# A change to a kernel

A Trainium2 kernel in Tile. Each change is traced through the code before it is run; then its result is given, and at the end why.

## The inputs

From the reference program:

~~~python
D_MODEL = 2048
BATCH = 1
SEQ = 256
DEPTH = 1
PLE_DIM = 256
ATTN_HEADS = 16
ATTN_KV_HEADS = 4
ATTN_HEAD_DIM = 64
ATTN_GROUP = ATTN_HEADS // ATTN_KV_HEADS
ATTN_Q_WIDTH = ATTN_HEADS * ATTN_HEAD_DIM
ATTN_KV_WIDTH = ATTN_KV_HEADS * ATTN_HEAD_DIM
WINDOW = 128
ATTN_BLOCK = 128
ROPE_THETA = 10000.0
HGRN_WIDTH = D_MODEL // 2
HGRN_EXPAND = 128
HGRN_HEADS = HGRN_WIDTH // HGRN_EXPAND
HGRN_DK = HGRN_EXPAND
HGRN_DV = HGRN_WIDTH // HGRN_HEADS
HGRN_CHUNK = 64
D_FF = ((8 * D_MODEL + 3 * 256 - 1) // (3 * 256)) * 256
RMS_EPS = 1e-6
IN_SIZES = (ATTN_Q_WIDTH, ATTN_KV_WIDTH, ATTN_KV_WIDTH,
            HGRN_HEADS * HGRN_DK, HGRN_HEADS * HGRN_DK, HGRN_HEADS * HGRN_DV, HGRN_HEADS * HGRN_DV,
            D_MODEL, D_MODEL)
IN_WIDTH = sum(IN_SIZES)
kernel_name = "hybrid_swa_sink_hgrn2_gated_block"
_drawn_inputs = setup_inputs
def setup_inputs(seed: int = 0) -> dict:
    key = jax.random.key(seed)
    ks = jax.random.split(key, 20)
    def dense(k, fan_in, fan_out):
        return jax.random.normal(k, (DEPTH, fan_in, fan_out), jnp.float32) * fan_in ** -0.5
    def gain(k, n):
        return 1.0 + 0.02 * jax.random.normal(k, (DEPTH, n), jnp.float32)
    return {
        "x": jax.random.normal(ks[0], (BATCH, SEQ, D_MODEL), jnp.float32),
        "p": jax.random.normal(ks[1], (DEPTH, BATCH, SEQ, PLE_DIM), jnp.float32),
        "positions": jnp.broadcast_to(jnp.arange(SEQ, dtype=jnp.int32), (BATCH, SEQ)),
        "g_mix_pre": gain(ks[2], D_MODEL),
        "w_in": dense(ks[3], D_MODEL, IN_WIDTH),
        "attn_sinks": jax.random.normal(ks[4], (DEPTH, ATTN_HEADS), jnp.float32),
        "hgrn_lb_logits": 0.5 * jax.random.normal(ks[5], (DEPTH + 1, HGRN_HEADS * HGRN_DK), jnp.float32),
        "hgrn_gnorm": gain(ks[6], HGRN_DV),
        "w_attn_branch": dense(ks[7], ATTN_Q_WIDTH, D_MODEL),
        "w_hgrn_branch": dense(ks[8], HGRN_HEADS * HGRN_DV, D_MODEL),
        "w_out": dense(ks[9], D_MODEL, D_MODEL),
        "g_mix_post": gain(ks[10], D_MODEL),
        "g_ffn_pre": gain(ks[11], D_MODEL),
        "w_gate_up": dense(ks[12], D_MODEL, 2 * D_FF),
        "w_down": dense(ks[13], D_FF, D_MODEL),
        "g_ffn_post": gain(ks[14], D_MODEL),
        "g_ple_pre": gain(ks[15], D_MODEL),
        "w_ple_gate": dense(ks[16], D_MODEL, D_MODEL),
        "w_ple_proj": dense(ks[17], PLE_DIM, D_MODEL),
        "g_ple_post": gain(ks[18], D_MODEL),
    }
def setup_inputs(seed=0):
    import zlib
    import numpy as np
    out = dict(_drawn_inputs(seed))
    spreads = {}
    factors = {'attn_sinks': 3.072,
     'hgrn_gnorm': 3.813,
     'g_mix_post': 3.904,
     'g_ffn_pre': 3.956,
     'g_ffn_post': 18.174,
     'g_ple_pre': 31.549,
     'g_ple_post': 25.215}
    for name, (base, spread) in spreads.items():
        noise = np.random.default_rng([zlib.crc32(name.encode()), seed]).standard_normal(out[name].shape)
        drawn = base * np.exp(spread * noise) if base else spread * noise
        out[name] = __import__('jax').numpy.asarray(drawn.astype(out[name].dtype))
    for name, factor in factors.items():
        out[name] = (out[name] * factor).astype(out[name].dtype)
    return out
~~~

## The kernel

This version passes the check below.

~~~python
import heapq
import math
from functools import partial
from collections import deque
from contextlib import ExitStack
import numpy as np
import concourse.bass as bass
import concourse.tile as tile
from concourse import mybir
from concourse._compat import with_exitstack
F32 = mybir.dt.float32
F32R = mybir.dt.float32r
I32 = mybir.dt.int32
AF = mybir.ActivationFunctionType
ALU = mybir.AluOpType
AX = mybir.AxisListType
P = 128
D = 2048
NB = 512
DFF = 5632
NJ = DFF // NB
NS = 59
EPS = 1e-6
NEG = -1.0e30
RND = 12582912.0
TABLES = (AF.Sigmoid, AF.Silu, AF.Exp, AF.Ln, AF.Sin)
TABLE_LOAD = 1.3
SPLIT, LOADED, PACE = 7, 5, 2.3
EXTRA = 6
LAG = 6
WIDE, SMALL = 0.227, 0.11
LATENCY = 0.2
MIXER = [5, 3, 7, 2, 6, 4, 8, 0, 11, 15, 1, 12, 9, 10, 16, 13, 17, 14, 18]
KGROUPS = [(0, 1), (2, 3), (4, 5), (6, 7), (8, 9, 10)]
def plan_of_weights():
    plan = []
    def add(w, ks, n):
        plan.extend((w, k, n * NB) for k in ks[::2])
    K8, K16 = list(range(8)), list(range(16))
    for n in range(4):
        add("w_ple_proj", [0, 1], n)
    for n in MIXER:
        add("w_in", K16, n)
    for n in range(4):
        add("w_attn_branch", K8, n)
        add("w_hgrn_branch", K8, n)
    for n in range(4):
        add("w_out", K16, n)
    for j in range(NJ):
        add("w_gate_up", K16, j)
        add("w_gate_up", K16, NJ + j)
    for pair in range(2):
        for js in KGROUPS:
            for n in range(2):
                add("w_down", [4 * j + i for j in js for i in range(4)], 2 * pair + n)
    for n in range(4):
        add("w_ple_gate", K16, n)
    return plan
@with_exitstack
def block_kernel(ctx: ExitStack, tc: tile.TileContext, I, out: bass.AP):
    nc = tc.nc
    cst = ctx.enter_context(tc.tile_pool(name="cst", bufs=1))
    slots = ctx.enter_context(tc.tile_pool(name="slots", bufs=1))
    wraw = ctx.enter_context(tc.tile_pool(name="wraw", bufs=LOADED))
    wsplit = ctx.enter_context(tc.tile_pool(name="wsplit", bufs=SPLIT + 1))
    psum = ctx.enter_context(tc.tile_pool(name="psum", bufs=1, space=bass.MemoryType.PSUM))
    clock = [8.0]
    written = {}
    def key(t):
        return getattr(t, "tensor", t).name
    class InOrder:
        def __init__(self, engine, us, per):
            self.engine, self.us, self.per, self.until, self.table = engine, us, per, 0.0, None
        def estimate(self, name, o, a, kw):
            n = 1
            for d in o.shape[1:]:
                n *= d
            table = next((x for x in a if x in TABLES), None)
            us = self.us + self.per * n + (TABLE_LOAD if table not in (None, self.table) else 0.0)
            self.table = table or self.table
            outs = [x for x in (o, kw.get("accum_out")) if x is not None]
            ins = [x for x in (*a, *kw.values()) if hasattr(x, "shape")]
            start = max([clock[0], self.until] + [written.get(key(x), 0.0) for x in outs + ins])
            self.until = start + us
            for x in outs:
                written[key(x)] = self.until + LATENCY
        def __getattr__(self, name):
            f = getattr(self.engine, name)
            def call(o, *a, **kw):
                if name != "dma_start":
                    self.estimate(name, o, a, kw)
                return tc.keep_in_program_order(f(o, *a, **kw))
            return call
    V = InOrder(nc.vector, 0.08, 0.00105)
    A = InOrder(nc.scalar, 0.16, 0.00095)
    G, T, S = InOrder(nc.gpsimd, 0.6, 0.002), InOrder(nc.tensor, 0.0, 0.0), InOrder(nc.sync, 0.0, 0.0)
    T.estimate = lambda name, o, a, kw: written.__setitem__(key(o), clock[0] + 0.3)
    count = [0]
    waiting = []
    def mm(*a, t=SMALL, **kw):
        clock[0] += t
        T.matmul(*a, **kw)
    def transpose(o, i, idn):
        clock[0] += SMALL
        T.transpose(o, i, idn)
    def step(gen):
        to = next(gen, None)
        if to is not None:
            if to is T:
                due = clock[0] + 0.2 + LATENCY
            elif isinstance(to, InOrder):
                due = max(clock[0], to.until) + LATENCY
            elif hasattr(to, "shape"):
                due = max(clock[0], written[key(to)])
            else:
                due = clock[0] + to
            count[0] += 1
            heapq.heappush(waiting, (due, count[0], gen))
    def chain(gen):
        step(gen)
    def pump():
        while waiting and waiting[0][0] <= clock[0]:
            step(heapq.heappop(waiting)[2])
    def hurry(done):
        while not done():
            step(heapq.heappop(waiting)[2])
    def nm(s):
        count[0] += 1
        return f"{s}_{count[0]}"
    free_slots, owner = deque(range(NS)), {}
    def slot(s, shape=(P, NB), dt=F32):
        i = free_slots.popleft()
        t = slots.tile(list(shape), dt, tag=f"s{i}", name=nm(s))
        owner[id(t)] = i, t
        return t
    def free(*tiles):
        for t in tiles:
            free_slots.append(owner.pop(id(t))[0])
    def small(s, n=1):
        return cst.tile([P, n], F32, tag=nm(s), name=nm(s))
    banks, bank_of = deque(range(8)), {}
    def bank(s):
        i = banks.popleft()
        t = psum.tile([P, NB], F32, tag=f"b{i}", name=nm(s))
        bank_of[id(t)] = i, t
        return t
    def drop(ps):
        banks.append(bank_of.pop(id(ps))[0])
    def acc():
        hurry(lambda: banks)
        return bank("acc")
    def misc():
        while len(banks) < 3:
            yield 0.3
        return bank("misc")
    def act(o, i, f, **kw):
        return A.activation(o, i, f, **kw)
    def tt(o, a, b, op):
        return V.tensor_tensor(o, a, b, op)
    def ts(o, a, s1, op0, s2=None, op1=None):
        if op1 is None:
            return V.tensor_scalar(o, a, s1, None, op0)
        return V.tensor_scalar(o, a, s1, s2, op0, op1)
    def stt(o, a, s, b, op0, op1):
        return V.scalar_tensor_tensor(o, a, s, b, op0, op1)
    def heads(t, d=P):
        return t.rearrange("p (h d) -> p h d", d=d)
    def cols(h, d=P):
        return slice(h * d, (h + 1) * d)
    D2 = {n: I[n].rearrange("o k n -> (o k) n") for n in (
        "w_in", "w_attn_branch", "w_hgrn_branch", "w_out", "w_gate_up", "w_down", "w_ple_proj", "w_ple_gate")}
    plan, loaded, ready, held, depth, paced = plan_of_weights(), deque(), deque(), [0], [2], [0.0]
    plan.reverse()
    in_pool, calm = deque(), [False]
    def load_pair():
        w, k, col = plan.pop()
        raw = wraw.tile([P, 2, NB], F32, tag="raw", name=nm("raw"))
        S.dma_start(raw, D2[w][k * P:(k + 2) * P, col:col + NB].rearrange("(c p) n -> p c n", p=P))
        loaded.append((w, k, col, raw))
    def split_pair():
        w, k, col, raw = loaded.popleft()
        if len(in_pool) < SPLIT + 1:
            hi = wsplit.tile([P, 2, NB], F32R, tag="wh", name=nm("wh"))
            lo = wsplit.tile([P, 2, NB], F32R, tag="wl", name=nm("wl"))
            act(hi, raw, AF.Copy)
            tt(lo, raw, hi.bitcast(F32), ALU.subtract)
            parts, done = [(hi[:, j, :], lo[:, j, :]) for j in range(2)], in_pool.popleft
            in_pool.append(k)
        else:
            parts = [(slot("wh", dt=F32R), slot("wl", dt=F32R)) for j in range(2)]
            for j in range(2):
                act(parts[j][0], raw[:, j, :], AF.Copy)
            for j in range(2):
                tt(parts[j][1], raw[:, j, :], parts[j][0].bitcast(F32), ALU.subtract)
            done = partial(free, *parts[0], *parts[1])
        ready.append(((w, k, col), parts, done))
    def prefetch():
        while loaded and (len(ready) < 2 or (
                not calm[0] and len(ready) + held[0] < depth[0] and clock[0] > paced[0])):
            paced[0] = max(paced[0], clock[0] - PACE) + PACE
            split_pair()
            if plan:
                load_pair()
    def terms(ps, lhs, k, parts, start, stop):
        xh, xl = lhs(k)
        wh, wl = parts
        mm(ps, xh, wh, t=WIDE, start=start, stop=False)
        mm(ps, xl, wh, t=WIDE, start=False, stop=False)
        mm(ps, xh, wl, t=WIDE, start=False, stop=stop)
    def stream(pss, lhs, w, ks, col, start=True, stop=True, lag=0, evac=None, last=False):
        n = len(ks) // 2
        pairs = {}
        def use(c, i):
            k = ks[2 * i]
            for j in range(2):
                terms(pss[c], lhs[c], k + j, pairs[i][0][j], start and i == 0 and j == 0,
                      stop and i == n - 1 and j == 1)
                if j == 0:
                    pump()
            if evac and i == n - 1:
                evac(c, pss[c])
        for i in range(n + lag):
            if lag and i in (lag, n):
                calm[0] = i == n and last
            if i < n:
                what, *pairs[i] = ready.popleft()
                assert what == (w, ks[2 * i], col), (what, w, ks[2 * i], col)
                held[0] += 1
                use(0, i)
                prefetch()
                pump()
            if i >= lag:
                use(1, i - lag)
                pairs[i - lag][1]()
                held[0] -= 1
                prefetch()
                pump()
    def block(w, ks, col, lhs, evac, lag=0, last=False):
        stream([acc(), acc()], lhs, w, ks, col, lag=lag, evac=evac, last=last)
    def lookup(groups):
        def there(g):
            return g in groups if isinstance(groups, dict) else len(groups) > g and groups[g] is not None
        def f(k):
            hurry(lambda: there(k // 4))
            hi, lo = groups[k // 4]
            return hi[:, k % 4, :], lo[:, k % 4, :]
        f.groups = groups
        return f
    def free_groups(groups):
        for pair in groups:
            free(*pair)
    junk = cst.tile([P, NB], mybir.dt.bfloat16, name="junk")
    table_row = cst.tile([1, 8], F32, name="table_row")
    def table(f):
        act(table_row, mhalf[:1], f)
    def square_sum(o, src, n=NB):
        act(junk[:, :n], src, AF.Square, accum_out=o)
    def transpose4(src):
        ps = yield from misc()
        for i in range(4):
            transpose(ps[:, cols(i)], src[:, cols(i)], ident)
        return ps
    def split(src, to, at):
        hi = slot("hi", (P, 4, P), F32R)
        lo = slot("lo", (P, 4, P), F32R)
        hf = hi.rearrange("p c t -> p (c t)")
        act(hf, src, AF.Copy)
        yield A
        tt(lo.rearrange("p c t -> p (c t)"), src, hf.bitcast(F32), ALU.subtract)
        to[at] = hi, lo
    def rstd(ss, n, width, m=1):
        t = ss
        if n > 1:
            t = small("ms", m)
            V.tensor_reduce(t, ss[:, :n], AX.X, ALU.add)
        u = small("mse", m)
        ts(u, t[:, :m], 1.0 / width, ALU.mult, EPS, ALU.add)
        r = small("rstd", m)
        G.tensor_tensor(r, u, mhalf[:, :m], ALU.pow)
        return r
    class Normed:
        def __init__(self, gcol0):
            self.gcol0, self.groups, self.ss, self.squared, self.r = gcol0, [None] * 4, small("ss", 4), 0, None
        def square(self, g, xt):
            self.squared += 1
            square_sum(self.ss[:, g:g + 1], xt)
        def hi(self, g, ps):
            c0 = self.gcol0 + 4 * g
            gain = [gcol[:, c0 + i:c0 + i + 1] for i in range(4)]
            hi = slot("hi", (P, 4, P), F32R)
            for i in range(4):
                act(hi[:, i, :], ps[:, cols(i)], AF.Copy, scale=gain[i])
            def lo():
                t = slot("lo", (P, 4, P), F32R)
                for i in range(4):
                    stt(t[:, i, :], ps[:, cols(i)], gain[i], hi[:, i, :].bitcast(F32), ALU.mult, ALU.subtract)
                drop(ps)
                self.groups[g] = hi, t
            return lo
        def add(self, g, xt):
            ps = yield from transpose4(xt)
            yield T
            lo = self.hi(g, ps)
            yield A
            lo()
        def ready(self):
            while self.r is None or clock[0] < self.due:
                yield 0.3
        def done(self):
            hurry(lambda: self.squared == 4)
            return rstd(self.ss, 4, D)
    x2 = I["x"].rearrange("o (c p) d -> (o c) p d", p=P)
    dram = ctx.enter_context(tc.tile_pool(name="dram", bufs=1, space=bass.MemoryType.DRAM))
    def load_x(c, g):
        t = slot("x")
        S.dma_start(t, x2[c, :, g * NB:(g + 1) * NB])
        return t
    ident = cst.tile([P, P], F32, name="ident")
    S.dma_start(ident, I["c_ident"])
    p2 = I["p"].rearrange("l o (c p) d -> p (l o c) d", p=P)
    pin = slot("pin")
    S.dma_start(pin.rearrange("p (c d) -> p c d", c=2), p2)
    xin = [[], []]
    for n, then_x in ((1, 1), (2, 1), (2, 2)):
        for _ in range(n):
            load_pair()
        for _ in range(then_x):
            for c in range(2):
                xin[c].append(load_x(c, len(xin[c])))
    gcol = cst.tile([P, 64], F32, name="gcol")
    mhalf = cst.tile([P, 8], F32, name="mhalf")
    V.memset(mhalf, -0.5)
    ones = cst.tile([P, P], F32, name="ones")
    V.memset(ones, 1.0)
    def gain_columns(names, at):
        row = slot("grow")
        n = 0
        for name in names:
            src = I[name].rearrange("o (c p) -> (o c) p", p=P)
            (A if at == 0 else G).dma_start(row[n:n + src.shape[0], :P], src)
            n += src.shape[0]
        if at:
            yield 10.0
        else:
            act(mhalf[:, 7:8], mhalf[:, 0:1], AF.Copy)
        ps = yield from misc()
        transpose(ps[:, :n], row[:n, :P], ident[:n, :n])
        V.tensor_copy(gcol[:, at:at + n], ps[:, :n])
        drop(ps)
        free(row)
    chain(gain_columns(["g_mix_pre"], 0))
    pT = {}
    def transpose_p():
        ps = yield from transpose4(pin)
        yield from split(ps, pT, 0)
        drop(ps)
        free(pin)
    chain(transpose_p())
    hurry(lambda: 0 in pT)
    lrow = slot("lrow")
    G.dma_start(lrow[:8, :256].rearrange("p (l d) -> p l d", d=P),
                I["hgrn_lb_logits"].rearrange("l (c p) -> c l p", p=P))
    ctri = slot("ctri")
    G.dma_start(ctri[:, :288], I["c_tri"])
    tri, stri, invf = ctri[:, 0:P], ctri[:, P:2 * P], ctri[:, 256:288]
    cmask = slot("cmask")
    G.dma_start(cmask[:, :320], I["c_lmask"])
    amask = slot("amask")
    G.dma_start(amask[:, :256], I["c_amask"])
    sinks = amask[:, 256:272]
    G.dma_start(sinks, I["attn_sinks"].rearrange("o h -> (o h)").partition_broadcast(P))
    posi = cst.tile([P, 2], I32, name="posi")
    G.dma_start(posi, I["positions"].rearrange("o (c p) -> p (o c)", p=P))
    lbs, oml = [slot("lb"), slot("lb")], [slot("oml"), slot("oml")]
    def lower_bounds():
        l0, l1, lm = lrow[:8, 0:P], lrow[:8, P:256], lrow[:8, 256:384]
        tt(lm, l0, l1, ALU.max)
        tt(l0, l0, lm, ALU.subtract)
        tt(l1, l1, lm, ALU.subtract)
        yield V
        act(lrow[:8, 0:256], lrow[:8, 0:256], AF.Exp)
        yield A
        tt(lm, l0, l1, ALU.add)
        V.reciprocal(lm, lm)
        tt(l0, l0, lm, ALU.mult)
        yield V
        lbd = dram.tile([8, P], F32, name="lbd")
        G.dma_start(lbd, l0)
        for g in range(2):
            G.dma_start(lbs[g], lbd[4 * g:4 * g + 4, :].rearrange("c p -> (c p)").partition_broadcast(P))
        free(lrow)
        yield 12.0
        for g in range(2):
            ts(oml[g], lbs[g], -1.0, ALU.mult, 1.0, ALU.add)
    K16 = list(range(16))
    projd = [[dram.tile([P, NB], F32, name=nm("projd")) for _ in range(4)] for _ in range(2)]
    norms = [Normed(0), Normed(0)]
    def p_lookup(c):
        return lambda k: (pT[0][0][:, 2 * c + k, :], pT[0][1][:, 2 * c + k, :])
    def add_xg(g):
        for c in range(2):
            chain(norms[c].add(g, xin[c][g]))
    def squares_x():
        for g in range(4):
            for c in range(2):
                yield A
                norms[c].square(g, xin[c][g])
                free(xin[c][g])
    def ev_p(n):
        def f(c, ps):
            t = slot("proj")
            act(t, ps, AF.Copy) if c == 0 else V.tensor_copy(t, ps)
            drop(ps)
            G.dma_start(projd[c][n], t)
            free(t)
        return f
    prefetch()
    for n in range(4):
        stream([acc(), acc()], [p_lookup(0), p_lookup(1)], "w_ple_proj", [0, 1], n * NB, evac=ev_p(n))
        if n in (0, 2):
            add_xg(n // 2)
    free(*pT[0])
    hT = [lookup(n.groups) for n in norms]
    first = [acc(), acc()]
    for g in range(4):
        for h in range(2):
            stream(first, hT, "w_in", [4 * g + 2 * h, 4 * g + 2 * h + 1], 5 * NB, g + h == 0, g + h == 4)
            if g in (1, 2) and h == 0:
                add_xg(g + 1)
        if g == 0:
            chain(lower_bounds())
        if g == 2:
            chain(squares_x())
        depth[0] += 1
    r1 = [n.done() for n in norms]
    rope = [{}, {}]
    def rotary_tables():
        n = 64
        posf = small("posf", 2)
        V.tensor_copy(posf, posi)
        work = slot("rot")
        used = [0]
        def tmp():
            used[0] += n
            return work[:, used[0] - n:used[0]]
        def rint(o, a, s):
            ts(o, a, s, ALU.mult, RND, ALU.add)
            ts(o, o, RND, ALU.subtract)
        two_pi = 2.0 * math.pi
        def parts(v):
            hi = math.floor(v * 512.0) / 512.0
            return hi, v - hi
        m2a, m2b = parts(2.0 ** 20 % two_pi)
        m1a, m1b = parts(2.0 ** 10 % two_pi)
        pa, pb = parts(two_pi)
        ang = tmp()
        for c in range(2):
            ts(ang[:, 32 * c:32 * c + 32], invf, posf[:, c:c + 1], ALU.mult)
        k2, k1, s, q, u = (tmp() for _ in range(5))
        yield 1.0
        rint(k2, ang, 2.0 ** -20)
        stt(ang, k2, -2.0 ** 20, ang, ALU.mult, ALU.add)
        rint(k1, ang, 2.0 ** -10)
        stt(ang, k1, -2.0 ** 10, ang, ALU.mult, ALU.add)
        ts(s, k1, m1a, ALU.mult)
        stt(s, k2, m2a, s, ALU.mult, ALU.add)
        yield 1.0
        tt(q, s, ang, ALU.add)
        rint(q, q, 1.0 / two_pi)
        stt(s, q, -pa, s, ALU.mult, ALU.add)
        tt(s, s, ang, ALU.add)
        ts(u, k1, m1b, ALU.mult)
        stt(u, k2, m2b, u, ALU.mult, ALU.add)
        stt(u, q, -pb, u, ALU.mult, ALU.add)
        tt(s, s, u, ALU.add)
        yield 1.0
        rint(q, s, 1.0 / two_pi)
        stt(s, q, -pa, s, ALU.mult, ALU.add)
        stt(s, q, -pb, s, ALU.mult, ALU.add)
        yield 1.0
        stt(u, s, -1.0, s, ALU.mult, ALU.max)
        ts(k1, s, 0.0, ALU.is_ge, 2.0, ALU.mult)
        ts(k1, k1, -1.0, ALU.add)
        ts(k2, u, -1.0, ALU.mult, math.pi, ALU.add)
        tt(k2, k2, u, ALU.min)
        ts(u, u, -1.0, ALU.mult, math.pi / 2, ALU.add)
        yield V
        act(u, u, AF.Sin)
        act(k2, k2, AF.Sin)
        yield 3.0
        tt(k2, k2, k1, ALU.mult)
        for c in range(2):
            t = slot("rope")
            at = 0
            for name, extra in (("k", 1.0), ("q", 0.125)):
                cr, sr, nr = (t[:, at + 32 * i:at + 32 * i + 32] for i in range(3))
                at += 96
                ts(cr, u[:, 32 * c:32 * c + 32], r1[c], ALU.mult, extra, ALU.mult)
                ts(sr, k2[:, 32 * c:32 * c + 32], r1[c], ALU.mult, extra, ALU.mult)
                ts(nr, sr, -1.0, ALU.mult)
                rope[c][name] = cr, sr, nr
            rope[c]["tile"] = t
            yield 1.0
        free(work)
    LN2 = math.log(2.0)
    BIG = 2.0 ** 80
    hg_lf, hg_k, hg_q, hg_v, hg_o = {}, {}, {}, {}, {}
    neg_r, r_q = [small("neg_r"), small("neg_r")], [small("r_q"), small("r_q")]
    for c in range(2):
        ts(neg_r[c], r1[c], -1.0, ALU.mult)
        ts(r_q[c], r1[c], 128.0 ** -0.5, ALU.mult)
    def evac_hf(g):
        def f(c, ps):
            s1, k, t = slot("f"), slot("k"), slot("t")
            act(s1, ps, AF.Sigmoid, scale=r1[c])
            act(k, ps, AF.Sigmoid, scale=neg_r[c])
            drop(ps)
            yield A
            tt(k, k, oml[g], ALU.mult)
            tt(s1, s1, oml[g], ALU.mult)
            tt(s1, s1, lbs[g], ALU.add)
            yield V
            ts(t, s1, 2.0 ** -40, ALU.is_lt, BIG, ALU.mult)
            stt(s1, t, 1.0, s1, ALU.add, ALU.mult)
            yield V
            act(s1, s1, AF.Ln)
            yield A
            stt(s1, t, -80.0 * LN2 / BIG, s1, ALU.mult, ALU.add)
            free(t)
            hg_lf[c, g], hg_k[c, g] = s1, k
            if c == 1:
                free(lbs[g], oml[g])
        return lambda c, ps: chain(f(c, ps))
    def evac_hq(g):
        def f(c, ps):
            q = slot("q")
            act(q, ps, AF.Sigmoid, scale=r1[c])
            yield A
            stt(q, ps, r_q[c], q, ALU.mult, ALU.mult)
            drop(ps)
            hg_q[c, g] = q
        return lambda c, ps: chain(f(c, ps))
    def evac_hi(g):
        def f(c, ps):
            v = slot("v")
            act(v, ps, AF.Copy, scale=r1[c])
            drop(ps)
            hg_v[c, g] = v
        return f
    scT = [slot("scT"), slot("scT")]
    for t in scT:
        G.memset(t, 0.0)
    hstate = {}
    yhT = [[None, None], [None, None]]
    def hgrn_core(c, g):
        while not all((c, g) in d for d in (hg_lf, hg_k, hg_q, hg_v)):
            yield 1.0
        yield V
        lf, k, q, v = hg_lf.pop((c, g)), hg_k.pop((c, g)), hg_q.pop((c, g)), hg_v.pop((c, g))
        sc = scT[c]
        ps = yield from misc()
        for h in range(4):
            mm(ps[:, cols(h)], lf[:, cols(h)], tri, start=True, stop=True)
        bT, qT, kT = slot("bT"), slot("qT"), slot("kT")
        yield T
        act(bT, ps, AF.Copy)
        drop(ps)
        ps = yield from transpose4(q)
        yield T
        act(qT, ps, AF.Copy)
        drop(ps)
        ps = yield from transpose4(k)
        yield T
        act(kT, ps, AF.Copy)
        drop(ps)
        xs = [slot("xx"), slot("xx")]
        def factors(lev):
            w = 1 << lev
            n = 256 // w
            def blk(t):
                return t.rearrange("p (n two w) -> p n two w", two=2, w=w)
            b, qv, kv = blk(bT), blk(qT), blk(kT)
            xx = xs[lev % 2]
            if lev == 0:
                e = xx[:, :256].rearrange("p (n w) -> p n w", w=1)
                tt(e, b[:, :, 1, :], b[:, :, 0, :], ALU.subtract)
                yield V
                act(e, e, AF.Exp)
                yield A
                tt(e, e, qv[:, :, 1, :], ALU.mult)
                tt(e, e, kv[:, :, 0, :], ALU.mult)
                return
            mid = b[:, :, 0, w - 1:w].broadcast_to([P, n, w])
            if lev < 5:
                el, er = blk(xx)[:, :, 0, :], blk(xx)[:, :, 1, :]
            else:
                el, er = (xx[:, cols(i, 256)].rearrange("p (n w) -> p n w", w=w) for i in range(2))
            tt(er, b[:, :, 1, :], mid, ALU.subtract)
            tt(el, mid, b[:, :, 0, :], ALU.subtract)
            yield V
            act(xx, xx, AF.Exp)
            yield A
            tt(er, er, qv[:, :, 1, :], ALU.mult)
            tt(el, el, kv[:, :, 0, :], ALU.mult)
        def scores(lev):
            w = 1 << lev
            nb = 64 // w
            def blk(t):
                return t.rearrange("p (n two w) -> p n two w", two=2, w=w)
            def right(t):
                return t.rearrange("p (h n two w) -> p h n two w", h=4, two=2, w=w)[:, :, :, 1, :]
            xx = xs[lev % 2]
            ps = yield from misc()
            if lev == 0:
                mm(ps[:, :256], ones, xx[:, :256], start=True, stop=True)
            else:
                for h in range(4):
                    if lev < 5:
                        xh = xx[:, cols(h)]
                        mm(ps[:, cols(h, 64)], xh, blk(xh)[:, :, 1, :], t=0.2, start=True, stop=True)
                    else:
                        mm(ps[:64, cols(h, 64)], xx[:, cols(h, 64)], xx[:, cols(4 + h, 64)],
                           start=True, stop=True)
            pv = ps[:, :256].rearrange("p (h t) -> p h t", h=4)
            if lev < 5:
                V.copy_predicated(
                    right(sc),
                    cmask[:, cols(lev, 64)].rearrange("p (n w) -> p n w", w=w).unsqueeze(1)
                    .broadcast_to([P, 4, nb, w]).bitcast(I32),
                    pv.rearrange("p h (n w) -> p h n w", w=w))
            elif lev == 5:
                V.tensor_copy(heads(sc)[0:32, :, 32:64], pv[0:32, :, 0:32])
                V.tensor_copy(heads(sc)[64:96, :, 96:128], pv[32:64, :, 32:64])
            else:
                V.tensor_copy(heads(sc)[0:64, :, 64:128], pv[0:64, :, :])
            drop(ps)
        yield A
        for lev in range(7):
            yield from factors(lev)
            yield V
            yield from scores(lev)
        d = small("d", 4)
        for h in range(4):
            V.tensor_tensor_reduce(xs[0][:, cols(h)], q[:, cols(h)], k[:, cols(h)], 1.0, 0.0,
                                   ALU.mult, ALU.add, d[:, h:h + 1])
        free(q)
        ke = xs[1]
        if c == 0:
            ps = yield from misc()
            mm(ps, stri, lf, t=0.9, start=True, stop=True)
            yield T
            act(ke, ps, AF.Exp)
            drop(ps)
            yield A
            tt(ke, ke, k, ALU.mult)
            yield V
            ps = yield from misc()
            for h in range(4):
                mm(ps[:, cols(h)], ke[:, cols(h)], v[:, cols(h)], start=True, stop=True)
            yield T
            st = slot("st")
            act(st, ps, AF.Copy)
            hstate[g] = st
            drop(ps)
        else:
            act(ke, bT, AF.Exp)
            yield A
            tt(ke, ke, qT, ALU.mult)
            yield V
            while g not in hstate:
                yield 1.0
        free(lf, k, kT, bT, qT)
        po = yield from misc()
        for h in range(4):
            mm(po[:, cols(h)], sc[:, cols(h)], v[:, cols(h)], start=True, stop=c == 0)
            if c == 1:
                mm(po[:, cols(h)], ke[:, cols(h)], hstate[g][:, cols(h)], start=False, stop=True)
        o = slot("o")
        ss = small("hss", 4)
        yield T
        for h in range(4):
            stt(o[:, cols(h)], v[:, cols(h)], d[:, h:h + 1], po[:, cols(h)], ALU.mult, ALU.add)
        drop(po)
        yield V
        for h in range(4):
            square_sum(ss[:, h:h + 1], o[:, cols(h)], P)
        yield A
        free(v, *xs)
        if c == 1:
            free(hstate.pop(g))
        hg_o[c, g] = o, rstd(ss, 1, P, 4)
    def hgrn(c):
        for g in range(2):
            yield from hgrn_core(c, g)
    def evac_hg(g):
        def f(c, ps):
            s1 = slot("sg")
            act(s1, ps, AF.Sigmoid, scale=r1[c])
            yield A
            stt(s1, ps, r1[c], s1, ALU.mult, ALU.mult)
            drop(ps)
            while (c, g) not in hg_o:
                yield 1.0
            yield G
            o, r = hg_o.pop((c, g))
            for h in range(4):
                stt(o[:, cols(h)], o[:, cols(h)], r[:, h:h + 1], s1[:, cols(h)], ALU.mult, ALU.mult)
            yield V
            ps = yield from transpose4(o)
            free(o)
            yield T
            act(s1, ps, AF.Copy, scale=gcol[:, 48:49])
            drop(ps)
            yield A
            yield from split(s1, yhT[c], g)
            free(s1)
        return lambda c, ps: chain(f(c, ps))
    kTp = [slot("kTp").rearrange("p (g k) -> p g k", g=2) for _ in range(2)]
    for t in kTp:
        G.memset(t, 0.0)
    vtok = slot("vtok").rearrange("p (c d) -> p c d", c=2)
    yaT = [[None, None], [None, None]]
    qrot = {}
    def rotate(ps, nh, tabs):
        cr, sr, nr = tabs
        m1, m2 = slot("m1"), slot("m2")
        w = 64 * nh
        pv = ps[:, :w].rearrange("p (h two d) -> p h two d", two=2, d=32)
        mv = m2[:, :w].rearrange("p (h two d) -> p h two d", two=2, d=32)
        tt(m1[:, :w].rearrange("p (a d) -> p a d", d=32), ps[:, :w].rearrange("p (a d) -> p a d", d=32),
           cr.unsqueeze(1).broadcast_to([P, 2 * nh, 32]), ALU.mult)
        tt(mv[:, :, 0, :], pv[:, :, 1, :], nr.unsqueeze(1).broadcast_to([P, nh, 32]), ALU.mult)
        tt(mv[:, :, 1, :], pv[:, :, 0, :], sr.unsqueeze(1).broadcast_to([P, nh, 32]), ALU.mult)
        return m1, m2
    def evac_kv(c, ps):
        def f():
            act(vtok[:, c, :], ps[:, 256:512], AF.Copy, scale=r1[c])
            m1, m2 = rotate(ps, 4, rope[c]["k"])
            drop(ps)
            tt(m1[:, :256], m1[:, :256], m2[:, :256], ALU.add)
            yield V
            pt = yield from misc()
            for i in range(2):
                transpose(pt[:, cols(i)], m1[:, cols(i)], ident)
            yield T
            for i in range(2):
                for g in range(2):
                    rows = cols(g, 64)
                    V.tensor_copy(kTp[i][rows, g, cols(c)], pt[rows, cols(i)])
            drop(pt)
            free(m1, m2)
        chain(f())
    def evac_q(n):
        def f(c, ps):
            m1, m2 = rotate(ps, 8, rope[c]["q"])
            drop(ps)
            qr = slot("qr")
            tt(qr.rearrange("p (j g d) -> p g j d", g=2, d=64), m1.rearrange("p (g j d) -> p g j d", g=2, d=64),
               m2.rearrange("p (g j d) -> p g j d", g=2, d=64), ALU.add)
            free(m1, m2)
            qrot[c, n] = qr
        return f
    def attention(c, n):
        while (c, n) not in qrot:
            yield 1.0
        yield V
        qr = qrot.pop((c, n))
        qT = slot("qTa")
        ps = yield from transpose4(qr)
        free(qr)
        yield T
        act(qT, ps, AF.Copy)
        drop(ps)
        nk = 1 + c
        per = 4 // nk
        y = yield from misc()
        mx, nmx, den, es = (small("soft", 8) for _ in range(4))
        yield A
        def weights(g, j0):
            ps = yield from misc()
            for i in range(per):
                mm(ps[:, cols(i, nk * P)], qT[:, cols(j0 + i)], kTp[n][:, g, 0:nk * P],
                   t=0.14, start=True, stop=True)
            s = slot("s")
            hb = 4 * g + j0
            hsl = slice(hb, hb + per)
            yield T
            for i in range(per):
                V.tensor_tensor_reduce(s[:, cols(i, nk * P)], ps[:, cols(i, nk * P)],
                                       amask[:, (1 - c) * P:256], 1.0, NEG, ALU.add, ALU.max,
                                       mx[:, hb + i:hb + i + 1])
            drop(ps)
            tt(mx[:, hsl], mx[:, hsl], sinks[:, 8 * n + hb:8 * n + hb + per], ALU.max)
            ts(nmx[:, hsl], mx[:, hsl], -1.0, ALU.mult)
            yield V
            for i in range(per):
                sl = s[:, cols(i, nk * P)]
                act(sl, sl, AF.Exp, bias=nmx[:, hb + i:hb + i + 1], accum_out=den[:, hb + i:hb + i + 1])
            yield A
            ps = yield from transpose4(s)
            pT = slot("pT")
            free(s)
            yield T
            act(pT, ps, AF.Copy)
            drop(ps)
            yield A
            kv = (2 * n + g) * 64
            for i in range(per):
                for b in range(nk):
                    mm(y[:, cols(hb + i, 64)], pT[:, cols(i * nk + b)], vtok[:, b, kv:kv + 64],
                       start=b == 0, stop=b == nk - 1)
            free(pT)
        for g in range(2):
            for j0 in range(0, 4, per):
                yield from weights(g, j0)
        free(qT)
        tt(es, sinks[:, 8 * n:8 * n + 8], nmx, ALU.add)
        yield V
        act(es, es, AF.Exp)
        yield A
        tt(den, den, es, ALU.add)
        V.reciprocal(den, den)
        ya = slot("ya")
        tt(heads(ya, 64), heads(y, 64), den.unsqueeze(2).broadcast_to([P, 8, 64]), ALU.mult)
        drop(y)
        yield V
        ps = yield from transpose4(ya)
        free(ya)
        yield T
        yield from split(ps, yaT[c], n)
        drop(ps)
    def attend(n):
        while n and yaT[1][0] is None:
            yield 1.0
        for c in range(2):
            yield from attention(c, n)
    def mixer_block(col, evac):
        block("w_in", K16, col * NB, hT, evac)
    gates = {}
    def gate(i, n):
        def f(c, ps):
            s = slot("gate")
            act(s, ps, AF.Sigmoid, scale=r1[c])
            drop(ps)
            gates[i, n, c] = s
        mixer_block(11 + 4 * i + n, f)
    for c in range(2):
        evac_hf(0)(c, first[c])
    depth[0] = SPLIT
    mixer_block(3, evac_hq(0))
    chain(gain_columns(["g_ffn_pre", "g_ple_pre", "hgrn_gnorm"], 16))
    mixer_block(7, evac_hi(0))
    chain(rotary_tables())
    for c in range(2):
        chain(hgrn(c))
    mixer_block(2, evac_kv)
    mixer_block(6, evac_hf(1))
    mixer_block(4, evac_hq(1))
    mixer_block(8, evac_hi(1))
    mixer_block(0, evac_q(0))
    chain(attend(0))
    gate(0, 0)
    gate(1, 0)
    mixer_block(1, evac_q(1))
    gate(0, 1)
    chain(attend(1))
    mixer_block(9, evac_hg(0))
    free(rope[0]["tile"], rope[1]["tile"])
    mixer_block(10, evac_hg(1))
    free(cmask, ctri, *scT)
    gate(1, 1)
    gate(0, 2)
    gate(1, 2)
    gate(0, 3)
    gate(1, 3)
    for n in norms:
        free_groups(n.groups)
    mT = [[None] * 4, [None] * 4]
    K8 = list(range(8))
    def branch(n):
        ga = [gates.pop((0, n, c)) for c in range(2)]
        gb = [gates.pop((1, n, c)) for c in range(2)]
        def ev_a(c, ps):
            tt(ga[c], ps, ga[c], ALU.mult)
            drop(ps)
        def ev_h(c, ps):
            def f():
                tt(gb[c], ps, gb[c], ALU.mult)
                drop(ps)
                tt(gb[c], gb[c], ga[c], ALU.add)
                yield V
                pm = yield from transpose4(gb[c])
                free(ga[c], gb[c])
                yield T
                yield from split(pm, mT[c], n)
                drop(pm)
            chain(f())
        block("w_attn_branch", K8, n * NB, [lookup(yaT[0]), lookup(yaT[1])], ev_a)
        block("w_hgrn_branch", K8, n * NB, [lookup(yhT[0]), lookup(yhT[1])], ev_h)
    for n in range(4):
        branch(n)
    for y in yaT + yhT:
        free_groups(y)
    def gain_row(name):
        src = I[name].rearrange("o d -> (o d)")
        row = [slot("gp") for _ in range(4)]
        for g in range(4):
            S.dma_start(row[g], src[g * NB:(g + 1) * NB].partition_broadcast(P))
        return row
    def post(gp):
        yg = [[None] * 4, [None] * 4]
        ss = [small("pss", 4), small("pss", 4)]
        def collect(n, c, ps):
            yg[c][n] = slot("yg")
            tt(yg[c][n], ps, gp[n], ALU.mult)
            square_sum(ss[c][:, n:n + 1], ps)
            drop(ps)
            if c == 1:
                free(gp[n])
        def apply(c, norm):
            def f():
                r = rstd(ss[c], 4, D)
                yield G
                lo = None
                for g in range(4):
                    stt(xr[c][g], yg[c][g], r, xr[c][g], ALU.mult, ALU.add)
                    free(yg[c][g])
                    if lo:
                        lo()
                    yield xr[c][g]
                    ps = yield from transpose4(xr[c][g])
                    lo = norm.hi(g, ps)
                lo()
                for g in range(4):
                    yield 1.0
                    norm.square(g, xr[c][g])
                yield A
                norm.r = norm.done()
                norm.due = clock[0] + 1.0
            chain(f())
        return collect, apply
    gp = gain_row("g_mix_post")
    xr = [[load_x(c, g) for g in range(4)] for c in range(2)]
    collect, apply = post(gp)
    mL = [lookup(mT[0]), lookup(mT[1])]
    table(AF.Silu)
    norm2 = [Normed(16), Normed(16)]
    def ev_out(n):
        def f(c, ps):
            collect(n, c, ps)
            if n == 3:
                free_groups(mT[c])
                apply(c, norm2[c])
        return f
    for n in range(4):
        depth[0] = SPLIT + EXTRA * (n > 0)
        block("w_out", K16, n * NB, mL, ev_out(n), LAG * (n == 3), n == 3)
    actT, parts = [[None] * NJ, [None] * NJ], []
    h2T = [lookup(n.groups) for n in norm2]
    def swiglu(j):
        sg = [None, None]
        def ev_g(c, ps):
            def f():
                yield from norm2[c].ready()
                t = slot("sg")
                act(t, ps, AF.Silu, scale=norm2[c].r)
                drop(ps)
                sg[c] = t
            chain(f())
        def ev_u(c, ps):
            def f():
                while sg[c] is None:
                    yield 0.3
                t = sg[c]
                stt(t, ps, norm2[c].r, t, ALU.mult, ALU.mult)
                drop(ps)
                yield V
                pa = yield from transpose4(t)
                free(t)
                yield T
                actT[c][j] = slot("actT")
                act(actT[c][j], pa, AF.Copy)
                drop(pa)
            chain(f())
        block("w_gate_up", K16, j * NB, h2T, ev_g, LAG * (j == 0))
        depth[0] = SPLIT
        if j == NJ - 1:
            parts.extend(act_parts(0, 0))
        block("w_gate_up", K16, DFF + j * NB, h2T, ev_u)
    def act_parts(pair, gi):
        hurry(lambda: all(actT[c][j] is not None for c in range(2) for j in KGROUPS[gi]))
        parts = [{}, {}]
        def f():
            for j in KGROUPS[gi]:
                for c in range(2):
                    yield from split(actT[c][j], parts[c], j)
                    if pair == 1:
                        free(actT[c][j])
                    yield 1.0
        chain(f())
        return parts
    for j in range(NJ):
        swiglu(j)
    for n in norm2:
        free_groups(n.groups)
    norm3 = [Normed(32), Normed(32)]
    steps = [(pair, gi) for pair in range(2) for gi in range(5)]
    gp = gain_row("g_ffn_post")
    collect, apply = post(gp)
    for at, (pair, gi) in enumerate(steps):
        if gi == 0:
            ps = [[acc(), acc()] for n in range(2)]
        js = KGROUPS[gi]
        ks = [4 * j + i for j in js for i in range(4)]
        ahead = act_parts(*steps[at + 1]) if at + 1 < len(steps) else None
        if at == 7:
            gp_ple = gain_row("g_ple_post")
            depth[0] = SPLIT + EXTRA
            table(AF.Sigmoid)
        lhs = [lookup(parts[c]) for c in range(2)]
        for n in range(2):
            col = (2 * pair + n) * NB
            last = pair == n == 1
            def evac(c, ps_c):
                collect(2 * pair + n, c, ps_c)
                if last:
                    apply(c, norm3[c])
            end = last and gi == 4
            stream(ps[n], lhs, "w_down", ks, col, gi == 0, gi == 4, LAG * end, evac if gi == 4 else None, end)
        for c in range(2):
            free_groups(parts[c].values())
        parts = ahead
    h3T = [lookup(n.groups) for n in norm3]
    proj = [[slot("proj") for _ in range(4)] for _ in range(2)]
    for n in range(4):
        for c in range(2):
            S.dma_start(proj[c][n], projd[c][n])
    ess = [small("ess", 5), small("ess", 5)]
    eg = [[None] * 4, [None] * 4]
    o2 = out.rearrange("o (c p) d -> (o c) p d", p=P)
    early = [small("early"), small("early")]
    def finish(c, s, t):
        u, r = small("u"), small("r")
        tt(u, ess[c][:, 3:4], ess[c][:, 4:5], ALU.add)
        stt(u, u, 1.0 / D, early[c], ALU.mult, ALU.add)
        G.tensor_tensor(r, u, mhalf[:, :1], ALU.pow)
        tt(t, s, gp_ple[3], ALU.mult)
        eg[c][3] = t
        for g in range(4):
            stt(eg[c][g], eg[c][g], r, xr[c][g], ALU.mult, ALU.add)
            S.dma_start(o2[c, :, g * NB:(g + 1) * NB], eg[c][g])
    def ev_s(n):
        def f(c, ps):
            if n == 0:
                yield 8.0
            yield from norm3[c].ready()
            s, t = slot("s"), slot("eg")
            m = 2 if n == 3 else 1
            w = NB // m
            for i in range(m):
                sl = cols(i, w)
                act(s[:, sl], ps[:, sl], AF.Sigmoid, scale=norm3[c].r)
                tt(s[:, sl], s[:, sl], proj[c][n][:, sl], ALU.mult)
                square_sum(ess[c][:, n + i:n + i + 1], s[:, sl], w)
            drop(ps)
            if n < 3:
                tt(t, s, gp_ple[n], ALU.mult)
                eg[c][n] = t
                free(proj[c][n], s)
            if n == 2:
                V.tensor_reduce(early[c], ess[c][:, :3], AX.X, ALU.add)
                ts(early[c], early[c], 1.0 / D, ALU.mult, EPS, ALU.add)
            if n == 3:
                finish(c, s, t)
        return lambda c, ps: chain(f(c, ps))
    for n in range(4):
        block("w_ple_gate", K16, n * NB, h3T, ev_s(n), LAG * (n in (0, 3)))
    hurry(lambda: not waiting)
_INS = ["x", "p", "positions", "g_mix_pre", "w_in", "attn_sinks", "hgrn_lb_logits", "hgrn_gnorm",
        "w_attn_branch", "w_hgrn_branch", "w_out", "g_mix_post", "g_ffn_pre", "w_gate_up", "w_down",
        "g_ffn_post", "g_ple_pre", "w_ple_gate", "w_ple_proj", "g_ple_post"]
_OUT = (1, 256, 2048)
def _constants():
    i = np.arange(P)
    ident = np.eye(P, dtype=np.float32)
    tri = (i[:, None] <= i[None, :]).astype(np.float32)
    stri = (i[:, None] > i[None, :]).astype(np.float32)
    half = 32
    inv_freq = np.float32(10000.0) ** (-np.arange(half, dtype=np.float32) / np.float32(half))
    ctri = np.concatenate([tri, stri, np.tile(inv_freq.astype(np.float32), (P, 1))], axis=1)
    amask = np.concatenate([np.where(i[None, :] > i[:, None], 0.0, NEG),
                            np.where(i[None, :] <= i[:, None], 0.0, NEG)], axis=1).astype(np.float32)
    levels = []
    for lev in range(5):
        w = 1 << lev
        t = np.array([b * 2 * w + w + o for b in range(64 // w) for o in range(w)])
        levels.append((i[:, None] // (2 * w) == t[None, :] // (2 * w)) & (i[:, None] % (2 * w) < w))
    lmask = np.concatenate(levels, axis=1).astype(np.float32)
    return {"c_ident": ident, "c_tri": ctri, "c_lmask": lmask, "c_amask": amask}
def kernel(**inputs):
    import concourse.bacc as _bacc
    from concourse.bass_utils import run_bass_kernel_spmd as _run
    nc = _bacc.Bacc("TRN2", target_bir_lowering=False, num_devices=1)
    host = {name: np.ascontiguousarray(inputs[name]) for name in _INS}
    host.update(_constants())
    arrays, aps = {}, {}
    for name, a in host.items():
        arrays[f"in_{name}"] = a
        aps[name] = nc.dram_tensor(f"in_{name}", a.shape, mybir.dt.from_np(a.dtype), kind="ExternalInput").ap()
    out = nc.dram_tensor("out_0", _OUT, F32, kind="ExternalOutput").ap()
    with tile.TileContext(nc) as tc:
        block_kernel(tc, aps, out)
    r = _run(nc, [arrays], core_ids=[0])
    return r.results[0]["out_0"]
~~~

## The check

Each version is built for the chip and then run in the instruction-level simulator with its race detector on. The run must end, and the outputs must be finite and agree with the reference within bounds. A version can fail by a data race, a semaphore race, a deadlock, NaN or inf, wrong values, a read of memory that it has not written, or a refusal by the build. The simulator fills memory that was never written with NaN and refuses most reads of bytes that still belong to an earlier tile. Tile gives a tile its slot at its first write; tiles of one tag take their slots in the order in which the code first writes them, while other ready work may be reordered; a deadlock over slots is found when the kernel is built.

## Change 1, to the kernel above

~~~diff
--- before.py
+++ after.py
@@ -417,16 +417,16 @@
     prefetch()
     for n in range(4):
         stream([acc(), acc()], [p_lookup(0), p_lookup(1)], "w_ple_proj", [0, 1], n * NB, evac=ev_p(n))
-        if n in (0, 2):
-            add_xg(n // 2)
+        if n in (0, 2, 3):
+            add_xg(n - n // 2)
     free(*pT[0])
     hT = [lookup(n.groups) for n in norms]
     first = [acc(), acc()]
     for g in range(4):
         for h in range(2):
             stream(first, hT, "w_in", [4 * g + 2 * h, 4 * g + 2 * h + 1], 5 * NB, g + h == 0, g + h == 4)
-            if g in (1, 2) and h == 0:
-                add_xg(g + 1)
+            if g + h == 0:
+                add_xg(3)
         if g == 0:
             chain(lower_bounds())
         if g == 2:
~~~

### Trace

1. Hunks.
 - First hunk part: the `w_ple_proj` loop now calls `add_xg(n - n // 2)` for n in (0, 2, 3). It touches PSUM banks from `misc()`, slots for `hi`/`lo`, and reads of `xin[c][g]`.
 - Second hunk part: in the `first` loop, `if g + h == 0: add_xg(3)` replaces the calls at g = 1 and 2 with h = 0. It touches the same resources while the `first` banks are open.

2. Index coverage. n=0 gives 0, n=2 gives 2-1=1, n=3 gives 3-1=2. `g + h == 0` holds only at g=0, h=0 and gives 3. Each group is added exactly once per chunk, so `norms[c].groups` gets all four entries. Closed.

3. Are the x tiles loaded by then? The `then_x` values 1, 1, 2 append four tiles to each `xin[c]` before any stream. Their loads stand on the sync queue among the first five `load_pair()` calls, which find `LOADED` = 5 buffers free, so no load waits on a split. `gcol` for the first gain is written by `chain(gain_columns(["g_mix_pre"], 0))`, which with eight banks free does not yield. Closed.

4. Banks. A `w_ple_proj` trip takes two and its evacuation drops them.
 - After n=3, even if add 1 still holds two, six are free and add 2 takes two, leaving four. `first` takes two, leaving at least two.
 - `add_xg(3)` needs `len(banks) >= 3`; otherwise `misc()` yields 0.3.
 - Could a later `hurry` spin on that at a frozen clock? The next lookup, at g=0, h=1, wants group 0, added four streams earlier. One stream is 12 matmuls of 0.227, about 2.7 us, and an add's activations cost about 1.1 per chunk. Adds 1 and 2 have one or more streams to finish and drop before g=1, and group 3 is wanted only at g=3. No spin follows.

5. Does a transpose disturb the open `first` group? `transpose4` writes a different bank, from `banks.popleft()`. The Trainium skill's PSUM page limits a zero region to the one bank containing the output, so the partial sums in `first` keep their bits. Closed.

6. Slots. At most eight x, sixteen hi/lo, `lrow`, `ctri`, `cmask`, `amask`, four lb/oml, two `pT`, one transient `proj` and `pin`/`grow` are live: about 36 of 59. `ready + held` stays ≤ 6 in the loop, so `in_pool` stays under 8 and `split_pair` takes no slots. Closed.

7. Is an x tile freed before its transpose is issued? `squares_x()` starts at the end of g=2 and frees `xin[c][g]` after its square. Add 3 now starts five streams before that instead of one, so the order is safer.

8. Timing by side effect: `lower_bounds()` writes `oml` only after its `yield 12.0`, while `evac_hf(0)` reads `oml[g]` with no guard. Moving adds 2 and 3 ahead of `chain(lower_bounds())` removes 16 transposes of 0.11, about 1.8 us of `clock`, from the gap. Can the read be issued first?
 - Needed: V work 0.64 + 0.2, Exp 1.7 + 0.2 with table load, V 0.64 + 0.2 or so, then 12: about 15.6. Backlog from splits and add 3, plus pump steps of 0.68, may bring this to 17-19.
 - Available: g=1..3 is six streams, 16.3.

9. Step 8 omits what follows the loop. `squares_x` needs eight activations of about 0.65, each behind a yield, and not all fit in g=3's 5.4 us, so `n.done()` runs `hurry` and pushes `A.until` past `clock`. The sigmoids then wait for `r1`: a reduce, a scalar op and the 0.6 `pow`, each with 0.2 latency, about 1.6. Two sigmoids with a table load add 2.6, then 0.2. The first `tt(k, k, oml[g], ALU.mult)` is due roughly 5 to 6 after the loop, so 21 to 22 after the chain began. The heap serves in order of due time, so `oml` is written first with a margin of a few microseconds. This is an estimate, not a guard.

10. Slot reuse order. Frees in the touched stretch come after the accesses of their tiles have been issued: `free(*pT[0])` after all four p streams, x tiles after squares, `lrow` after its DMA. A later tile in a recycled slot therefore waits only on earlier instructions in each kept program order, and no cycle forms.

11. Weighing. No certain fault was found. The riskiest access is the unguarded read of `oml` in `evac_hf`, closed by the delay through `r1 = [n.done() for n in norms]` and the 12 us yield's earlier due time. The bank wait of add 3 closes at `while len(banks) < 3`. Numerics are unchanged, as the same values reach the same matmuls. The forecast is a pass, with some doubt left on the timing margin.

Verdict before the run: it passes the check (chance of passing: 86 in 100).

### Result

The version read memory that it had not written, or went out of bounds.

~~~text
RuntimeError: Attempt to read data for sbuf tensor oml_27_137 (id: 36) accessed memory that's uninitialized
~~~

## Trying a fix

The message says that `oml_27_137` was read uninitialized. Counting the `nm` calls and the one counted `step` from `pin` gives number 27 to the first `oml` slot, so `oml[0]`. Only `evac_hf(0)` reads it, in `tt(k, k, oml[g], ALU.mult)`, while `lower_bounds` writes it after `yield 12.0`. Step 8 saw that gap and step 9 closed it by an estimated margin. Moving adds 2 and 3 ahead took 16 transposes, 1.76 of `clock`, out of the gap. It also put 16 more scaled copies of about 0.28 on `A` before the chain starts, likely a backlog for its Exp. A repair has to order the issue of the read after the write. A flag tested at the reader does so whatever the load, and covers `lbs` and `evac_hf(1)` too.

~~~diff
--- before.py
+++ after.py
@@ -373,4 +373,5 @@
     G.dma_start(posi, I["positions"].rearrange("o (c p) -> p (o c)", p=P))
     lbs, oml = [slot("lb"), slot("lb")], [slot("oml"), slot("oml")]
+    bounds = []
     def lower_bounds():
         l0, l1, lm = lrow[:8, 0:P], lrow[:8, P:256], lrow[:8, 256:384]
@@ -393,4 +394,5 @@
         for g in range(2):
             ts(oml[g], lbs[g], -1.0, ALU.mult, 1.0, ALU.add)
+            bounds.append(g)
     K16 = list(range(16))
     projd = [[dram.tile([P, NB], F32, name=nm("projd")) for _ in range(4)] for _ in range(2)]
@@ -517,4 +519,6 @@
             drop(ps)
             yield A
+            while g not in bounds:
+                yield 0.3
             tt(k, k, oml[g], ALU.mult)
             tt(s1, s1, oml[g], ALU.mult)
~~~

`bounds` gets g only after the write of `oml[g]` is issued, and the `lbs` DMAs are issued earlier still, so neither is read unwritten. The new risk is a spin inside `hurry` at a frozen clock. Both banks are dropped before the wait, and the next `acc()` and lookups find banks and groups present, so none should spin. If chunk 1 passes chunk 0, its free still comes three yields later. A different unguarded timing remains a small doubt. Chance of passing: 90 in 100.

The patched version passed the check.

The run confirms that ordering the read after the write of `oml` passes the check; the patched version was not run on a chip. The flag cures the fault and keeps every line of change 1. It gives up only the chance to issue the reader early. The backlog on `A` was not measured. `evac_kv` looks up `rope[c]["k"]` with no wait for `rotary_tables()`. There the entry is made only after its writes are issued, so a lookup that comes too early would stop the build with a missing key; a like guard would let it wait.

## Why change 1 failed

The rule, from the code: a due time in `clock` is an estimate, not a dependency. Tile can order a read after a write only when the write is emitted first. Before the change, adds 2 and 3 fell between the start of `lower_bounds()` and the reader, and their work kept the reader late enough. A chip would be harmed (not run): the emitted order multiplies by whatever bytes the slot holds.

The trace in hindsight. Step 8 found the right pair and asked the right question; step 9 closed it with an estimate, "a margin of a few microseconds", and step 11 took that as a closing line although step 9 itself said "not a guard".

Step 8's sum was low. In `estimate`, `written[key(x)] = self.until + LATENCY` puts 0.2 between dependent operations on the same `lrow`. Each group of three 128-wide vector operations therefore ends after about 1.04, not 0.64, plus 0.2 for the yield. The sum is about 16.4, not 15.6, before any backlog and pump delay; that already slightly exceeds the 16.3 of the six remaining streams. The allowance for backlog, up to 17-19, was likely low too. A rough hand tally of `estimate` from `clock = [8.0]` puts `A.until` about 6.5 past `clock` when `chain(lower_bounds())` is called. With the `Exp` behind that, the write comes due 21.6 or more after the chain began (the backlog on `V` not counted), and step 9's margin against 21 to 22 is gone.

Of the work that left the gap, step 8 counted only the transposes. Its backlog named the splits and add 3 but not add 2, and it did not take out of the gap the `hi` activations of adds 2 and 3, about 6.9 on `A` with the same 0.2 between those on one `hi` tile (step 4's 1.1 per chunk is about 1.7). The printed `while (c, g) not in hg_o` and similar guards elsewhere show what `evac_hf` lacked.

To carry over. When a change moves work around chained generators that are ordered by an estimated clock, check each read of what another generator writes: either the code's own order already emits the write first, or the read needs a flag or dictionary guard. Treat a `yield` of fixed time before a write as no protection, however large the estimated margin.
